# A change to a kernel

A Trainium2 kernel in raw Bass. Each change is traced through the code before it is run; then its result is given, and at the end why.

## The inputs

From the reference program:

~~~python
D_MODEL = 1024
BATCH = 1
SEQ = 256
DEPTH = 1
D_MIX = D_MODEL
CONV_WIDTH = D_MIX // 2
CONV_GROUPS = 8
CONV_K = 3
DN_WIDTH = D_MIX - CONV_WIDTH
DN_HEADS = 4
DN_HEAD_DIM = DN_WIDTH // DN_HEADS
DN_CONV_K = 4
DN_CHUNK = 64
IN_COLS = 3 * CONV_WIDTH + 4 * DN_WIDTH + 2 * DN_HEADS
MEM_LEN = 256
X_HEADS = 4
X_HEAD_DIM = D_MODEL // X_HEADS
PEER_HEADS = 8
PEER_KEYS = 128
PEER_EXPERTS = PEER_KEYS * PEER_KEYS
PEER_TOPK = 16
PEER_QDIM = 128
PEER_HALF = PEER_QDIM // 2
PEER_BLOCK = 128
EPS = 1e-6
DEPTH_2 = 2
GRID_W = 64
CTX_LEN = 256
N_MIXERS = 4
MIX_CONV = 0
MIX_POOL = 1
MIX_MLA = 2
MIX_CHUNK = 3
BRANCH = D_MODEL
CONV_WIDTH_2 = 31
POOL_WINDOWS = (2, 4, 8, 16)
POOL_GROUP = BRANCH // len(POOL_WINDOWS)
MLA_HEADS = D_MODEL // 128
MLA_NOPE = 128
MLA_ROPE = 64
MLA_V = 128
MLA_Q_RANK = 3 * D_MODEL // 8
MLA_KV_RANK = D_MODEL // 4
MLA_KVC = MLA_KV_RANK + MLA_ROPE
MLA_SCALE = (MLA_NOPE + MLA_ROPE) ** -0.5
ROPE_THETA = 10000.0
Q_BLOCK = 128
CHUNK = 128
def setup_inputs(seed=0):
    out = dict(first_inputs(seed))
    for name, value in second_inputs(seed + 1).items():
        if name != "x":
            out[name + "_2"] = value
    return out
def setup_inputs(seed=0):
    import zlib
    import numpy as np
    out = dict(_drawn_inputs(seed))
    spreads = {}
    factors = {'dn_norm': 5.277,
     'norm_x': 8.0,
     'norm_mem': 8.0,
     'norm_ffn': 15.006,
     'norm_final': 2.884,
     'norm_g_2': 3.661,
     'b_mod_2': 6.945,
     'cv_db_2': 8.0,
     'cv_ln_g_2': 7.356,
     'cv_ln_b_2': 33.805,
     'pl_scale_2': 6.447}
    for name, (base, spread) in spreads.items():
        noise = np.random.default_rng([zlib.crc32(name.encode()), seed]).standard_normal(out[name].shape)
        drawn = base * np.exp(spread * noise) if base else spread * noise
        out[name] = jnp.asarray(drawn.astype(out[name].dtype))
    for name, factor in factors.items():
        out[name] = (out[name] * factor).astype(out[name].dtype)
    return out
~~~

## The kernel

This version passes the check below. Parts that the changes do not touch are left out, as marked.

~~~python
from contextlib import ExitStack
import concourse.bass as bass
from concourse import mybir
F32 = mybir.dt.float32
U32 = mybir.dt.uint32
ALU = mybir.AluOpType
ACT = mybir.ActivationFunctionType
AX_X = mybir.AxisListType.X
P = 128
D = 1024
S = 256
KB = D // P
TT = S // P
CHUNK = 64
NH = 4
PH, TOPK, KEYS = 8, 16, 128
TAPS, DN_TAPS, CV_TAPS = 3, 4, 31
# ... lines 18 to 28 left out
CONST = {}
# ... lines 30 to 35 left out
NCONST_KEPT = CONST["count_inv"][0]
# ... lines 37 to 41 left out
CHAIN_UNITS = [["q", "k", "v", "b", "c", "h", "z", "mem_k0", "mem_k1", "mem_v0", "mix_out0", "mix_out1", "xq0", "xq1", "mem_v1",
# ... lines 43 to 45 left out
LOADS = [(t, u) for t in range(TT) for u in CHAIN_UNITS[t]] + [(2, u) for u in LAST_UNITS]
W_SLOTS = 3
LOAD_SLOT = ([i % 3 for i in range(len(CHAIN_UNITS[0]))] + [1 - i % 2 for i in range(len(CHAIN_UNITS[1]))]
             + [i % 3 for i in range(len(LAST_UNITS))])
LOAD_NO = {tu: i for i, tu in enumerate(LOADS)}
LOAD_COUNT = [LOAD_SLOT[:i + 1].count(LOAD_SLOT[i]) for i in range(len(LOADS))]
# ... lines 52 to 54 left out
LAST_BANKS = 4
LAST_PAIRS = {u: (4 if u == "grp" else 2) for u in LAST_UNITS}
FIRST_LAST = {}
_n = 0
for _u in LAST_UNITS:
    FIRST_LAST[_u] = _n
# ... lines 61 to 66 left out
for _i, _n in enumerate([f"mem_v1{h}{g}" for h in "ab" for g in range(4)]):
    FILLS[0].setdefault(35 + _i // 2, []).append((_n[:-1], int(_n[-1])))
for _i, _n in enumerate([f"{u}{g}" for u in ("c", "h", "z") for g in range(4)]):
    FILLS[1].setdefault(FILL_FROM - 1 + _i, []).append((_n[:-1], int(_n[-1])))
# ... lines 71 to 81 stand in the diff
    TILES += ["ss_x.0", "logits.0", "ss_mem.0", "ss_x.1"] if _t == 0 else ["logits.1"]
    TILES += [f"{n}.{_t}" for n in CHAIN_TILES]
    for _c in (2 * _t, 2 * _t + 1):
        TILES += ([f"wS{_c}"] if _c else []) + [f"o{_c}"] + ([f"dS{_c}"] if _c < 3 else [])
# ... lines 86 to 91 left out
ROUNDS = 2 * GROUPS
GATHERS = ROUNDS * TOPK
RING = 8
# ... lines 95 to 117 left out
def build(nc, x_t, mem_t, cols_d, c_d, const_d, small_d, keys_d, units_d, grp_d, mod_d, uv_d, out_d, dbg=None):
    with ExitStack() as ctx:
        def sb(name, shape, dt=F32):
            return ctx.enter_context(nc.sbuf_tensor(name, shape, dt))
        sems = {}
        def sem(name):
            if name not in sems:
                sems[name] = ctx.enter_context(nc.semaphore(name))
            return sems[name]
        hA = sb("hA", [P, KB, S])
        xn = sb("xn", [P, KB, S])
# ... lines 129 to 139 left out
        tiny = sb("tiny", [P, 16, NH])
# ... lines 141 to 145 left out
        ps = ctx.enter_context(nc.psum_tensor("ps", [P, 8, 512], F32))
        def col(name, i=0, n=1):
            return cols[:, COLS[name][0] + i:COLS[name][0] + i + n]
        def cst(name):
            return const[:, CONST[name][0]:CONST[name][0] + CONST[name][1]]
        ident, ones = cst("ident"), cst("ones")
        def area(first, n):
            return arena[:, first:first + n]
# ... lines 154 to 166 left out
        R = 12288
        kbe, kdec, vbeta, qdec, E, N_, NT, T_, T_T, off32, off64, intra, Y = (heads(R + 512 * i) for i in range(13))
# ... lines 169 to 192 left out
        M4 = M3 + 4096
# ... lines 194 to 208 left out
        topv, topi, topf, pab, pabf, picked = small(0), small(1, U32), small(2), small(3, U32), small(4), small(5)
        best, posn, gexp = small(6)[:, 0], small(7, U32)[:, 0], small(8)[:, 0]
        gsum = small(9)[:, 0, 0:1]
        hB = blocks(area(12288, 2048), KB)
# ... lines 213 to 219 stand in the diff
        pooled = blocks(area(18944, 2048), KB)
        count_inv = area(20992, 1024)
        sq_all = blocks(area(M3, 2048), KB)
        rms, root1, both = (area(M3 + 2048 + S * i, S).unsqueeze(1) for i in range(3))
        counts = {}
        def post(ins, name):
            counts[name] = counts.get(name, 0) + 1
            ins.then_inc(sem(name), 1)
            return counts[name]
        def signal(eng, name, n=1):
            counts[name] = counts.get(name, 0) + n
            eng.sem_inc(sem(name), n)
# ... lines 232 to 235 left out
        def need(eng, name, n=1):
            eng.wait_ge(sem(name), n)
        def tile_bank(name):
            return 4 + TILE_NO[name] % TILE_BANKS
        def tile_ps(name):
            return ps[:, tile_bank(name), :]
        def tile_heads(name):
            return blocks(tile_ps(name), NH)
        def tile_ready(eng, name):
            eng.wait_ge(sem("tiles"), TILE_NO[name] + 1)
        def tile_used(ins, name):
            ins.then_inc(sem(f"tile_free{tile_bank(name)}"), 1)
        def tile_used_wait(eng, ins, name):
            tile_used(ins, name)
            eng.wait_ge(sem(f"tile_free{tile_bank(name)}"), TILE_NO[name] // TILE_BANKS + 1)
# ... lines 251 to 258 left out
        def last_ps(p):
            return ps[:, p % LAST_BANKS, :]
        def last_ready(eng, p):
            eng.wait_ge(sem("last_pairs"), p + 1)
        def last_used_wait(eng, ins, p):
            ins.then_inc(sem(f"last_free{p % LAST_BANKS}"), 1)
            eng.wait_ge(sem(f"last_free{p % LAST_BANKS}"), p // LAST_BANKS + 1)
# ... lines 266 to 275 left out
        def _(sp):
            sp.dma_start(hA[:, :, tokens(0)], x_t[:, :, tokens(0)]).then_inc(sem("x_in0"), 16)
            sp.dma_start(cols[:], cols_d).then_inc(sem("cols_in"), 16)
# ... lines 279 to 287 stand in the diff
                    sp.wait_ge(sem("last_pairs"), FIRST_LAST[before[-1][1]] + LAST_PAIRS[before[-1][1]])
# ... lines 289 to 294 stand in the diff
                    a = UNITS.index(u)
                    sp.dma_start(wring[:, slot].rearrange("p k n -> p (k n)"),
                                 units_d[a if a < UNITS.index("grp") else a - 1]).then_inc(sem(f"w_in{slot}"), 16)
                if n == 0:
                    sp.dma_start(mem_n, mem_t).then_inc(sem("mem_in"), 16)
                if n == 2:
                    sp.dma_start(hA[:, :, tokens(1)], x_t[:, :, tokens(1)]).then_inc(sem("x_in1"), 16)
            for i in range(4):
                need(sp, "result", 2 * (i + 1))
                sp.dma_start(out_d[:, 2 * i:2 * i + 2], hB[:, 2 * i:2 * i + 2]).then_inc(sem("stored"), 16)
            sp.wait_ge(sem("stored"), 4 * 16)
        @block.gpsimd
        def _(pool):
# ... lines 308 to 312 left out
            for n in range(GATHERS):
# ... lines 314 to 316 left out
                if n >= RING:
                    pool.wait_ge(sem(f"row_free{b}"), n // RING)
                pool.indirect_dma_start(ring[b], None, uv_d, bass.IndirectOffsetOnAxis(ap=idx[:, n:n + 1], axis=0)
                                        ).then_inc(sem(f"row_in{b}"), 16)
        @block.tensor
        def _(pe):
            def tile_begin(name):
                n = TILE_NO[name]
                if n >= TILE_BANKS:
                    pe.wait_ge(sem(f"tile_free{tile_bank(name)}"), n // TILE_BANKS)
                return tile_ps(name)
            def sum_channels(name, src, width, ready=None):
                out = tile_begin(name)
                for k in range(KB):
                    if ready:
                        ready(k)
                    mm = pe.matmul(out[:, 0:width], lhsT=ones, rhs=src[:, k, :], start=(k == 0), stop=(k == KB - 1))
                post(mm, "tiles")
            def pair_begin(t, name, first_half):
                n = PAIR_NO[t, name]
                if first_half:
                    load = LOAD_NO[t, name.rstrip("ab") if name.startswith("mem") else name]
                    pe.wait_ge(sem(f"w_in{LOAD_SLOT[load]}"), 16 * LOAD_COUNT[load])
# ... lines 340 to 342 left out
            def unit(t, name, src, step, ready=None, between=None):
                w = wring[:, LOAD_SLOT[LOAD_NO[t, name]]]
                out = pair_begin(t, name, True)
                for j in range(4):
                    for k in range(KB):
                        if ready and j == 0:
                            ready(k)
                        mm = pe.matmul(out[:, j * P:(j + 1) * P], lhsT=w[:, k, j * P:(j + 1) * P], rhs=src[:, k, :],
                                       start=(k == 0), stop=(k == KB - 1))
                    if j == 1:
                        step()
                        if between:
                            between()
                post(mm, "pairs")
                step()
# ... lines 358 to 379 left out
            def four(name, lhs, rhs, transpose=False):
                out = tile_begin(name)
                for h in range(NH):
                    o = out[:, h * P:(h + 1) * P]
                    if transpose:
                        mm = pe.transpose(o, lhs(h), ident)
                    else:
                        mm = pe.matmul(o, lhsT=lhs(h), rhs=rhs(h), start=True, stop=True)
                post(mm, "tiles")
# ... lines 389 to 433 left out
            def chain(t, step):
# ... lines 435 to 442 left out
                def next_sums():
                    need(pe, "x1_squares", 1)
                    sum_channels("ss_x.1", sq_x1, P)
# ... lines 446 to 450 left out
                else:
                    need(pe, "x1_normed", 1)
                    unit(t, "q", x, step)
                if t == 0:
                    pe.wait_ge(sem("small_in"), 16)
                out = tile_begin(f"logits.{t}")
                for k in range(KB):
# ... lines 458 to 465 stand in the diff
                        post(pe.matmul(out, lhsT=ones, rhs=norm2[:, 512 * i:512 * (i + 1)], start=True, stop=True), "tiles")
                unit(t, "b", x, step, between=qk_sums)
                if t == 0:
# ... lines 469 to 487 left out
                need(pe, "NT_ready", 3 * t + 1)
                four(f"P2.{t}", lambda h: NT[:, h], lambda h: N_[:, h])
                four(f"PT2.{t}", lambda h: N_[:, h], lambda h: NT[:, h])
# ... lines 491 to 497 stand in the diff
                four(f"PT4.{t}", lambda h: N_[:, h], lambda h: NT[:, h])
# ... lines 499 to 519 stand in the diff
                need(pe, "TT_ready", 6 * t + 5)
# ... lines 521 to 527 stand in the diff
                step()
                need(pe, "TT_ready", 6 * t + 6)
                need(pe, "tokens_kv", t + 1)
                four(f"u.{t}", lambda h: T_T[:, h], lambda h: vbeta[:, h])
# ... lines 532 to 543 left out
                        post(mm, "tiles")
# ... lines 545 to 553 left out
                    post(mm, "tiles")
# ... lines 555 to 558 left out
                        post(mm, "tiles")
# ... lines 560 to 562 left out
                post(pe.matmul(out, lhsT=ones, rhs=o_norm, start=True, stop=True), "tiles")
# ... lines 564 to 585 left out
                    post(mm, "tiles")
# ... lines 587 to 593 left out
                    post(mm, "tiles")
# ... lines 595 to 606 left out
                    post(mm, "tiles")
# ... lines 608 to 624 left out
                        post(mm, "tiles")
# ... lines 626 to 646 left out
                    quarter(1, u, g)
                at[0] += 1
            chain(1, beside)
            for s in range(CHAIN_STEPS[1] - EARLY, SLOTS):
# ... lines 651 to 696 stand in the diff
            last_unit("pl_v0", xn, ready=lambda k: need(pe, "shifted", KB + k + 1))
            for n in ("pl_v1", "pl_g0", "pl_g1"):
                last_unit(n, xn)
            load = LOAD_NO[2, "grp"]
            wg = wring[:, LOAD_SLOT[load]].rearrange("p k n -> p (k n)")[:, 0:2048].rearrange("p (k n) -> p k n", k=8)
            pe.wait_ge(sem(f"w_in{LOAD_SLOT[load]}"), 16 * LOAD_COUNT[load])
            for g in range(4):
                p = FIRST_LAST["grp"] + g
                pe.wait_ge(sem(f"last_free{p % LAST_BANKS}"), p // LAST_BANKS)
# ... lines 706 to 714 left out
        def _(act):
            def go(ins, name):
                return did(act, ins, name)
            logs = [False]
            def table(of_logs):
                if of_logs and not logs[0]:
                    act.preload_act_table_set("natural_log_exp_and_others")
                logs[0] = of_logs
            def inverse_root(src, out, scale, name, tile=None):
                table(True)
                ins = act.activation(out, src, ACT.Ln, bias=cst("eps"), scale=scale)
                if tile:
                    tile_used_wait(act, ins, tile)
# ... lines 728 to 730 left out
            def gate_exp(r):
                act.wait_ge(sem("gate_arg"), r + 1)
                act.activation(gexp, gexp, ACT.Exp, accum_out=gsum).then_inc(sem("gate_exp"), 1)
# ... lines 734 to 739 left out
            def tokens_out(q):
                act.wait_ge(sem(f"row_free{(2 * TOPK * (q + 1) - 1) % RING}"), 2 * TOPK * (q + 1) // RING)
# ... lines 742 to 786 left out
            def chain(t, step):
# ... lines 788 to 791 left out
                def tile_copy(name, dst, done):
                    tile_ready(act, f"{name}.{t}")
                    tile_used_wait(act, act.copy(dst, tile_heads(f"{name}.{t}")), f"{name}.{t}")
                    signal(act, done)
                if t == 0:
# ... lines 797 to 799 left out
                    act.dma_start(const[:, CONST_FIRST:], const_d[:, CONST_FIRST:NCONST_KEPT]).then_inc(sem("const2_in"), 16)
# ... lines 801 to 825 left out
                qkv_in(1)
                if t == 0:
                    tile_ready(act, "ss_mem.0")
# ... lines 829 to 834 stand in the diff
                    go(act.activation(silu_c, silu_c, ACT.Silu), "silu_c")
                step()
                step()
# ... lines 838 to 844 left out
                for i, n in enumerate(("ss_q", "ss_k")):
                    tile_ready(act, f"{n}.{t}")
                    inverse_root(tile_ps(f"{n}.{t}"), norm2[:, 512 * i:512 * (i + 1)], 1.0, "qk_rinv", f"{n}.{t}")
# ... lines 848 to 859 stand in the diff
                step()
                need(act, "gcum", t + 1)
                go(act.activation(tiny[:, 10], tiny[:, 9], ACT.Exp), "act_step")
                go(act.activation(tiny[:, 12], tiny[:, 11], ACT.Exp), "exp_gd")
# ... lines 864 to 872 left out
                tile_copy("P2", N_, "N_ready")
                step()
                tile_ready(act, f"PT4.{t}")
                tile_copy("P4", N_, "N_ready")
                step()
                tile_copy("P8", N_, "N_ready")
                step()
                step()
                tile_copy("Y32", Y, "Y_ready")
                step()
                step()
                tile_copy("Y64", Y, "Y_ready")
# ... lines 885 to 889 left out
                for c in (2 * t, 2 * t + 1):
# ... lines 891 to 893 left out
                    tile_used_wait(act, act.copy(oT[:, :, CHUNK * (c % 2):CHUNK * (c % 2 + 1)],
# ... lines 895 to 914 left out
                for g in range(2):
                    step()
                    need(act, "att_max", 2 * t + g + 1)
                    for i in range(2):
                        h_no = 2 * g + i
                        ins = act.activation(prob[:, h_no], tile_ps(f"att_s{g}.{t}")[:, i * S:(i + 1) * S], ACT.Exp,
                                             bias=tiny[:, 14, h_no:h_no + 1], scale=float(S) ** -0.5, accum_out=tiny[:, 15, h_no:h_no + 1])
# ... lines 922 to 948 left out
                def score_copy(r, half):
# ... lines 950 to 954 left out
                    tile_used_wait(act, act.copy(dst, tile_heads(name)), name)
# ... lines 956 to 970 left out
            act.dma_start(const[:, 0:CONST_FIRST], const_d[:, 0:CONST_FIRST]).then_inc(sem("const_in"), 16)
# ... lines 972 to 996 left out
            def shifted(layer):
                for k in range(KB):
                    need(act, "unshifted", KB * layer + k + 1)
                    last = post(act.activation(xn[:, k], xn[:, k], ACT.Identity, bias=modc[:, 24 * layer + k:24 * layer + k + 1]), "shifted")
                need(act, "shifted", last)
            shifted(0)
            def gate_sigmoid(k):
                last_ready(act, FIRST_LAST["cv_ab0"] + k)
                if k >= 2:
                    need(act, "glu", k - 1)
                go(act.activation(sgb[:, k % 2], last_ps(FIRST_LAST["cv_ab0"] + k)[:, S:], ACT.Sigmoid), "sig_b")
            def gate_silu(u, i):
                p = FIRST_LAST[u] + i
                last_ready(act, p)
                last_used_wait(act, act.activation(gT[:, 2 * i:2 * i + 2, :], blocks(last_ps(p), 2), ACT.Silu), p)
                signal(act, "gT")
            def sums_root(name, out, done):
                tile_ready(act, name)
                inverse_root(tile_ps(name)[:, 0:S], out, 1.0 / D, done, name)
            table(False)
# ... lines 1017 to 1033 stand in the diff
            table(True)
            for i in range(4):
                need(act, "centred", i + 1)
                last = post(act.activation(sq_all[:, 2 * i:2 * i + 2, :], yc[:, 2 * i:2 * i + 2, :], ACT.Square), "last_squares")
            need(act, "last_squares", last)
# ... lines 1039 to 1044 stand in the diff
                need(act, "h4", 2 * (i + 1))
                if i == 0:
                    table(True)
                last = post(act.activation(sq_all[:, 2 * i:2 * i + 2, :], hA[:, 2 * i:2 * i + 2, :], ACT.Square), "last_squares")
# ... lines 1049 to 1051 left out
            for i in range(4):
                p = FIRST_LAST["pl_v0"] + i
                last_ready(act, p)
                last_used_wait(act, act.copy(vpad[:, 2 * i:2 * i + 2, 8:8 + S], blocks(last_ps(p), 2)), p)
# ... lines 1056 to 1060 left out
        def _(dve):
            V = nc.vector
            def go(ins, name="dve_step"):
                return did(dve, ins, name)
# ... lines 1065 to 1148 left out
            def slot(s):
# ... lines 1150 to 1167 left out
                if s >= 2:
                    n = BATCH * (s - 1) - 1
                    dve.wait_ge(sem(f"row_free{n % RING}"), n // RING + 1)
# ... lines 1171 to 1174 left out
            def chain(t, step):
# ... lines 1176 to 1180 left out
                    go(V.tensor_tensor(x[:, k], h[:, k], col(gain, k.start, n).unsqueeze(2).broadcast_to([P, n, P]), ALU.mult), "xn")
# ... lines 1182 to 1185 left out
                def residual(u, half, gain):
                    k = slice(4 * half, 4 * half + 4)
                    pair_ready(dve, t, u)
                    pair_used_wait(dve, V.tensor_tensor(h[:, k], blocks(pair_ps(t, u), 4), h[:, k], ALU.add), t, u)
# ... lines 1190 to 1198 left out
                    go(V.tensor_tensor(x, x, r.broadcast_to([P, KB, P]), ALU.mult), "xn")
                else:
                    go(V.tensor_copy(qkv_pad[:, :, 0:3], qkv_halo[:]), "pads")
                def qkv_conv(i):
                    need(dve, "qkv_in", 3 * t + i + 1)
                    for b in range(4 * i, 4 * i + 4, 4):
                        for tap in range(DN_TAPS):
                            for k in range(b, b + 4):
                                w = col("dn_conv_w", 12 * tap + k)
                                src = qkv_pad[:, k, tap:tap + P]
                                if tap == 0:
                                    last = post(V.tensor_scalar(qkv[:, k], src, w, None, ALU.mult), "dn_tap")
                                else:
                                    need(dve, "dn_tap", last - 3)
                                    last = post(V.scalar_tensor_tensor(out=qkv[:, k], in0=src, scalar=w, in1=qkv[:, k],
# ... lines 1214 to 1226 left out
                go(V.tensor_copy(tiny[:, 1], lg[:, 0:4]))
                tile_used_wait(dve, V.tensor_tensor(tiny[:, 3], lg[:, 4:8], col("dt_bias", 0, NH), ALU.add), f"logits.{t}")
                go(V.scalar_tensor_tensor(out=tiny[:, 4], in0=tiny[:, 3], scalar=-1.0, in1=tiny[:, 3], op0=ALU.mult, op1=ALU.max), "z_abs")
                go(V.tensor_scalar(tiny[:, 3], tiny[:, 3], 0.0, None, ALU.max))
# ... lines 1231 to 1236 stand in the diff
                if t == 0:
                    dve.wait_ge(sem("mem_in"), 16)
                    need(dve, "rinv_mem", 1)
                    for k in range(KB):
                        last = post(V.scalar_tensor_tensor(out=mem_n[:, k], in0=mem_n[:, k], scalar=col("norm_mem", k), in1=rinv_mem,
                                                           op0=ALU.mult, op1=ALU.mult), "mem_n")
                step()
                q_, k_ = qkv[:, 0:4], qkv[:, 4:8]
                need(dve, "qk_rinv", 2 * t + 2)
# ... lines 1246 to 1256 stand in the diff
                def mask(name):
                    return cst(name).unsqueeze(1).broadcast_to([P, NH, P])
                step()
                tile_ready(dve, f"gcum.{t}")
                go(V.tensor_copy(tiny[:, 9], tile_ps(f"gcum.{t}")[:, 0:4]))
                tile_used_wait(dve, V.tensor_tensor(tiny[:, 11], tile_ps(f"gcum.{t}")[:, 4:8], tiny[:, 9], ALU.subtract), f"gcum.{t}")
                signal(dve, "gcum")
                need(dve, "egB", t + 1)
                tile_used_wait(dve, V.tensor_tensor(E, tile_heads(f"gB.{t}"), each(tiny[:, 9]), ALU.subtract), f"gB.{t}")
# ... lines 1266 to 1274 left out
                tile_used_wait(dve, V.tensor_tensor(kdec, tile_heads(f"ktok.{t}"), each(egd), ALU.mult), f"ktok.{t}")
                tile_ready(dve, f"vtok.{t}")
                tile_used_wait(dve, V.tensor_tensor(vbeta, tile_heads(f"vtok.{t}"), each(beta), ALU.mult), f"vtok.{t}")
# ... lines 1278 to 1281 left out
                tile_used_wait(dve, V.tensor_tensor(Y, tile_heads(f"KK.{t}"), E, ALU.mult), f"KK.{t}")
                go(V.tensor_tensor(Y, Y, each(beta), ALU.mult))
                go(V.scalar_tensor_tensor(out=N_, in0=Y, scalar=-1.0, in1=mask("strict16"), op0=ALU.mult, op1=ALU.mult), "N16")
                go(V.tensor_tensor(E, E, mask("causal"), ALU.mult))
                tile_ready(dve, f"QK.{t}")
# ... lines 1287 to 1293 stand in the diff
                signal(dve, "TT_ready")
                def next_power(n):
                    tile_ready(dve, f"PT{n}.{t}")
                    tile_used_wait(dve, V.tensor_copy(NT, tile_heads(f"PT{n}.{t}")), f"PT{n}.{t}")
                    signal(dve, "NT_ready")
                def gather_up(name, dst, op, done):
                    tile_used_wait(dve, V.tensor_tensor(dst, dst, tile_heads(f"{name}.{t}"), op), f"{name}.{t}")
                    signal(dve, done)
                step()
                next_power(2)
# ... lines 1304 to 1322 stand in the diff
                gather_up("T32", T_, ALU.subtract, "T_ready")
                step()
                step()
                tile_ready(dve, f"TT64.{t}")
                gather_up("TT64", T_T, ALU.subtract, "TT_ready")
                step()
                def short_conv():
                    need(dve, "bT", t + 1)
                    for i in range(TAPS):
                        for b in range(4):
                            src, w = hc_pad[:, b, i:i + P], col("conv_w", 4 * i + b)
                            if i == 0:
                                last = post(V.tensor_scalar(yT[:, b], src, w, None, ALU.mult), "c_tap")
                            else:
                                need(dve, "c_tap", last - 3)
                                last = post(V.scalar_tensor_tensor(out=yT[:, b], in0=src, scalar=w, in1=yT[:, b],
# ... lines 1339 to 1343 left out
                for c in (2 * t, 2 * t + 1):
# ... lines 1345 to 1348 left out
                    if c:
                        tile_ready(dve, f"wS{c}")
                        tile_used_wait(dve, V.tensor_tensor(v_new[rows], u_tok[rows], tile_heads(f"wS{c}")[rows], ALU.subtract), f"wS{c}")
# ... lines 1352 to 1357 left out
                    if c < 3:
                        tile_ready(dve, f"dS{c}")
                        if c:
                            tile_used_wait(dve, V.tensor_tensor(S_st, S_aged, tile_heads(f"dS{c}"), ALU.add), f"dS{c}")
                        else:
                            tile_used_wait(dve, V.tensor_copy(S_st, tile_heads("dS0")), "dS0")
# ... lines 1364 to 1423 left out
                go(V.tensor_tensor(x, x, r.broadcast_to([P, KB, P]), ALU.mult), "xn")
# ... lines 1425 to 1462 left out
            def norm_mod(src, gain, by):
                for k in range(KB):
                    last = post(V.scalar_tensor_tensor(out=xn[:, k], in0=src[:, k], scalar=gain[:, k:k + 1], in1=by,
# ... lines 1466 to 1476 left out
            for k in range(KB):
                last = post(V.scalar_tensor_tensor(out=hB[:, k], in0=hA[:, k], scalar=col("norm_final", k), in1=root1[:, 0],
                                                   op0=ALU.mult, op1=ALU.mult), "h3")
            need(dve, "h3", last)
            def glu(k):
                p = FIRST_LAST["cv_ab0"] + k
                need(dve, "sig_b", k + 1)
                last_used_wait(dve, V.tensor_tensor(ypad[:, k, 15:15 + S], last_ps(p)[:, 0:S], sgb[:, k % 2], ALU.mult), p)
# ... lines 1485 to 1494 stand in the diff
                        last = post(V.tensor_scalar(acc, x, w, None, ALU.mult), "tap")
                    else:
                        need(dve, "tap", last - 1)
# ... lines 1498 to 1521 stand in the diff
                yi = yc[:, 2 * i:2 * i + 2]
                last = post(V.tensor_tensor(yi, yi, rms.broadcast_to([P, 2, S]), ALU.subtract), "centred")
            need(dve, "centred", last)
# ... lines 1525 to 1532 stand in the diff
                for i in range(4):
                    p = FIRST_LAST[unit0] + i
                    last_ready(dve, p)
                    for j in range(2):
                        k = 2 * i + j
                        ins = V.scalar_tensor_tensor(out=dst[:, k], in0=last_ps(p)[:, j * S:(j + 1) * S],
# ... lines 1539 to 1550 left out
            dve.wait_ge(sem("count_in"), 16)
            for g in range(4):
# ... lines 1553 to 1560 left out
                first = 8 - w // 2
# ... lines 1562 to 1565 left out
            for g in range(4):
# ... lines 1567 to 1569 left out
                for j in range(2):
                    k = 2 * g + j
                    ins = V.scalar_tensor_tensor(out=ycn[:, k], in0=last_ps(p)[:, j * S:(j + 1) * S], scalar=col("pl_scale", k),
# ... lines 1573 to 1579 left out
def kernel(**inputs):
# ... lines 1581 to 1589 left out
    def unit(w, c=None):
        return w.reshape(KB, P, 512).transpose(1, 0, 2).reshape(P, KB * 512)
    w_in = a["w_in"][0]
# ... lines 1593 to 1646 left out
~~~

## The check

Each version is built for the chip and then run in the instruction-level simulator with its race detector on. The run must end, and the outputs must be finite and agree with the reference within bounds. A version can fail by a data race, a semaphore race, a deadlock, NaN or inf, wrong values, a read of memory that it has not written, or a refusal by the build. The simulator fills memory that was never written with NaN and refuses most reads of bytes that still belong to an earlier tile.

## Change 1, to the kernel above

~~~diff
--- before.py
+++ after.py
@@ -71,11 +71,12 @@
 FILLED = [{s + 1: [u for u, g in f if g == 3] for s, f in FILLS[t].items()} for t in range(TT)]
 MOD_CHUNKS = 24
 MOD_BUFFERS = 4
-MOD_STEP = {**{s: 1 for s in range(12, 26)}, **{s: 2 for s in range(27, 35)}, **{s: 1 for s in range(35, 41)},
-            **{s: 2 for s in range(41, 47)}}
+MOD_STEP = {**{s: 1 for s in (10, 11, 12, 13, 14, 16, 17)}, 15: 2, **{s: 2 for s in range(18, 26)}, **{s: 1 for s in range(27, 35)},
+            **{s: 1 for s in range(37, 40)}, **{s: 2 for s in range(41, 47)}}
+assert sum(MOD_STEP.values()) == 2 * MOD_CHUNKS
 TILE_BANKS = 3
 CHAIN_TILES = (["ss_q", "ss_k", "gcum", "gB", "ktok", "vtok", "KK", "QK", "NT"]
-               + ["P2", "PT2", "T2", "TT2", "P4", "PT4", "T4", "TT4", "P8", "T8", "TT8", "Y32", "T32", "TT32", "Y64", "TT64"]
+               + ["P2", "PT2", "TT2", "P4", "PT4", "TT4", "P8", "TT8", "Y32", "T16", "T32", "TT32", "Y64", "TT64"]
                + ["intraT", "u", "wT"])
 TILES = []
 for _t in range(TT):
@@ -213,7 +214,7 @@
         ypad = area(0, 8 * 286).rearrange("p (b t) -> p b t", b=KB)
         sgb = blocks(area(2304, 512), 2)
         odd_taps = area(2816, S)
-        tap_diag = area(M4, CV_TAPS * P).rearrange("p (a c) -> p a c", a=CV_TAPS)
+        tap_diag = [area(a, CV_TAPS * P).rearrange("p (a c) -> p a c", a=CV_TAPS) for a in (M4, 14336)]
         yc, gT, ycn = (blocks(area(5120 + 2048 * i, 2048), KB) for i in range(3))
         vpad = area(14336, 8 * 272).rearrange("p (b t) -> p b t", b=KB)
         win = [area(16512 + 544 * i, 544).rearrange("p (b t) -> p b t", b=2) for i in range(4)]
@@ -279,9 +280,10 @@
             for n, (t, u) in enumerate(LOADS):
                 slot = LOAD_SLOT[n]
                 before = [LOADS[i] for i in range(n) if LOAD_SLOT[i] == slot]
+                if (t, u) == (2, "cv_ab0"):
+                    sp.wait_ge(sem(f"row_in{RING - 1}"), 16 * (GATHERS // RING))
                 if (t, u) == (2, "cv_ab2"):
                     sp.wait_ge(sem("chain_done"), TT)
-                    sp.dma_start(count_inv, const_d[:, NCONST_KEPT:]).then_inc(sem("count_in"), 16)
                     sp.wait_ge(sem("row_free6"), GATHERS // RING)
                     sp.wait_ge(sem("row_free7"), GATHERS // RING)
                 elif before and before[-1][0] == 2:
@@ -289,6 +291,8 @@
                 elif before:
                     b, v = before[-1]
                     sp.wait_ge(sem("pairs"), PAIR_NO[b, v + "b" if v.startswith("mem") else v] + 1)
+                if u == "cv_g0":
+                    sp.dma_start(count_inv, const_d[:, NCONST_KEPT:]).then_inc(sem("count_in"), 16)
                 if u == "grp":
                     sp.dma_start(wring[:, slot, 0:4, :].rearrange("p k n -> p (k n)"), grp_d).then_inc(sem(f"w_in{slot}"), 16)
                 else:
@@ -458,8 +462,10 @@
                     mm = pe.matmul(out[:, 0:8], lhsT=x[:, k, :], rhs=small_w[:, k, :], start=(k == 0), stop=(k == KB - 1))
                 post(mm, "tiles")
                 unit(t, "k", x, step, between=None if t else memory_sums)
-                unit(t, "v", x, step, between=None if t else next_sums)
+                unit(t, "v", x, step)
                 def qk_sums():
+                    if t == 0:
+                        next_sums()
                     for i, n in enumerate(("ss_q", "ss_k")):
                         need(pe, "qk_squares", 2 * t + i + 1)
                         out = tile_begin(f"{n}.{t}")
@@ -491,7 +497,6 @@
                 step()
                 need(pe, "N_ready", 3 * t + 1)
                 need(pe, "TT_ready", 6 * t + 1)
-                four(f"T2.{t}", lambda h: T_T[:, h], lambda h: N_[:, h])
                 four(f"TT2.{t}", lambda h: N_[:, h], lambda h: T_T[:, h])
                 need(pe, "NT_ready", 3 * t + 2)
                 four(f"P4.{t}", lambda h: NT[:, h], lambda h: N_[:, h])
@@ -499,21 +504,20 @@
                 step()
                 need(pe, "N_ready", 3 * t + 2)
                 need(pe, "TT_ready", 6 * t + 2)
-                four(f"T4.{t}", lambda h: T_T[:, h], lambda h: N_[:, h])
                 four(f"TT4.{t}", lambda h: N_[:, h], lambda h: T_T[:, h])
                 need(pe, "NT_ready", 3 * t + 3)
                 four(f"P8.{t}", lambda h: NT[:, h], lambda h: N_[:, h])
                 step()
                 need(pe, "N_ready", 3 * t + 3)
                 need(pe, "TT_ready", 6 * t + 3)
-                four(f"T8.{t}", lambda h: T_T[:, h], lambda h: N_[:, h])
                 four(f"TT8.{t}", lambda h: N_[:, h], lambda h: T_T[:, h])
                 step()
                 need(pe, "TT_ready", 6 * t + 4)
                 four(f"Y32.{t}", lambda h: off32[:, h], lambda h: T_T[:, h])
+                four(f"T16.{t}", lambda h: T_T[:, h], None, transpose=True)
                 step()
                 need(pe, "Y_ready", 2 * t + 1)
-                need(pe, "T_ready", 5 * t + 4)
+                need(pe, "T_ready", 2 * t + 1)
                 four(f"T32.{t}", lambda h: Y[:, h], lambda h: T_[:, h])
                 four(f"TT32.{t}", lambda h: T_[:, h], lambda h: Y[:, h])
                 step()
@@ -521,7 +525,7 @@
                 four(f"Y64.{t}", lambda h: off64[:, h], lambda h: T_T[:, h])
                 step()
                 need(pe, "Y_ready", 2 * t + 2)
-                need(pe, "T_ready", 5 * t + 5)
+                need(pe, "T_ready", 2 * t + 2)
                 four(f"TT64.{t}", lambda h: T_[:, h], lambda h: Y[:, h])
                 need(pe, "intra", t + 1)
                 four(f"intraT.{t}", lambda h: intra[:, h], None, transpose=True)
@@ -651,46 +655,52 @@
                 slot(s)
             tokens_back(GROUPS - 1)
             h3_sums(1)
-            def last_unit(u, rhs, ready=None, between=None):
+            def last_half(u, i, rhs, ready=None, between=None):
                 load = LOAD_NO[2, u]
                 w = wring[:, LOAD_SLOT[load]]
-                pe.wait_ge(sem(f"w_in{LOAD_SLOT[load]}"), 16 * LOAD_COUNT[load])
+                p = FIRST_LAST[u] + i
+                if i == 0:
+                    pe.wait_ge(sem(f"w_in{LOAD_SLOT[load]}"), 16 * LOAD_COUNT[load])
+                if p >= LAST_BANKS:
+                    pe.wait_ge(sem(f"last_free{p % LAST_BANKS}"), p // LAST_BANKS)
+                out = last_ps(p)
+                for j in range(2):
+                    if j and between:
+                        between()
+                    for k in range(KB):
+                        if ready and i == 0 and j == 0:
+                            ready(k)
+                        mm = pe.matmul(out[:, j * S:(j + 1) * S], lhsT=w[:, k, (2 * i + j) * P:(2 * i + j + 1) * P],
+                                       rhs=rhs[:, k, :], start=(k == 0), stop=(k == KB - 1))
+                post(mm, "last_pairs")
+            def last_unit(u, rhs, ready=None):
                 for i in range(2):
-                    if i and between:
-                        between()
-                    p = FIRST_LAST[u] + i
-                    if p >= LAST_BANKS:
-                        pe.wait_ge(sem(f"last_free{p % LAST_BANKS}"), p // LAST_BANKS)
-                    out = last_ps(p)
-                    for j in range(2):
-                        for k in range(KB):
-                            if ready and i == 0 and j == 0:
-                                ready(k)
-                            mm = pe.matmul(out[:, j * S:(j + 1) * S], lhsT=w[:, k, (2 * i + j) * P:(2 * i + j + 1) * P],
-                                           rhs=rhs[:, k, :], start=(k == 0), stop=(k == KB - 1))
-                    post(mm, "last_pairs")
+                    last_half(u, i, rhs, ready)
             def squared(n):
                 return lambda k: need(pe, "last_squares", 4 * n + k // 2 + 1) if k % 2 == 0 else None
             for i in range(4):
                 last_unit(f"cv_ab{i}", xn, ready=(lambda k: need(pe, "shifted", k + 1)) if i == 0 else None)
             last_unit("cv_g0", xn)
-            need(pe, "tap_diag", CV_TAPS)
-            need(pe, "glu", 1)
-            for tap in range(CV_TAPS):
-                mm = pe.matmul(ps[:, 7, 0:S], lhsT=tap_diag[:, tap, :], rhs=ypad[:, 0, tap:tap + S], start=(tap == 0), stop=(tap == CV_TAPS - 1))
-            post(mm, "conv_sums")
-            def mean_of(order):
-                for k in order:
-                    if k:
-                        need(pe, "conv_dve", k)
-                    else:
-                        need(pe, "conv_pe", 1)
-                    mm = pe.matmul(tile_ps("mean")[:, 0:S], lhsT=ones, rhs=yc[:, k, :], start=(k == 0), stop=(k == KB - 1))
-                return mm
+            last_half("cv_g1", 0, xn)
+            for i, (b, first, n) in enumerate(((7, 0, S), (6, P, P))):
+                need(pe, "tap_diag", CV_TAPS * (i + 1))
+                need(pe, "glu", b + 1)
+                out = tile_begin("ss_m1")[:, 0:n] if i else ps[:, 7, 0:n]
+                for tap in range(CV_TAPS):
+                    mm = pe.matmul(out, lhsT=tap_diag[i][:, tap, :], rhs=ypad[:, b, first + tap:first + tap + n],
+                                   start=(tap == 0), stop=(tap == CV_TAPS - 1))
+                post(mm, "conv_sums")
             tile_begin("mean")
-            last_unit("cv_g1", xn, between=lambda: mean_of(range(KB - 1)))
-            post(mean_of((KB - 1,)), "tiles")
-            sum_channels("var", sq_all, S, squared(0))
+            for k in (0, 1, 2, 3, 4, 5, 7, 6):
+                if k == 7:
+                    need(pe, "conv_pe", 1)
+                else:
+                    need(pe, "conv_dve", k + 1)
+                if k == 6:
+                    need(pe, "conv_pe", 2)
+                mm = pe.matmul(tile_ps("mean")[:, 0:S], lhsT=ones, rhs=yc[:, k, :], start=(k == 0), stop=(k == 6))
+            post(mm, "tiles")
+            last_half("cv_g1", 1, xn, between=lambda: sum_channels("var", sq_all, S, squared(0)))
             last_unit("cv_out0", ycn, ready=lambda k: need(pe, "cv_y", k + 1))
             last_unit("cv_out1", ycn)
             sum_channels("ss_m1", sq_all, S, squared(1))
@@ -829,6 +839,13 @@
                     inverse_root(tile_ps("ss_mem.0")[:, 0:S], rinv_mem, 1.0 / D, "rinv_mem", "ss_mem.0")
                     act.wait_ge(sem("x_in1"), 16)
                     go(act.activation(sq_x1, hA[:, :, tokens(1)], ACT.Square), "x1_squares")
+                table(True)
+                need(act, "z_abs", t + 1)
+                go(act.activation(tiny[:, 2], tiny[:, 1], ACT.Exp, scale=-1.0), "act_step")
+                go(act.activation(tiny[:, 5], tiny[:, 4], ACT.Exp, scale=-1.0), "act_step")
+                if t == 0:
+                    go(act.activation(tiny[:, 6], col("a_log", 0, NH), ACT.Exp), "act_step")
+                go(act.activation(tiny[:, 5], tiny[:, 5], ACT.Ln, bias=cst("one")), "ln_z")
                 qkv_silu(0)
                 if t == 0:
                     act.wait_ge(sem("c_in"), 16)
@@ -848,12 +865,6 @@
                 if t == 0:
                     tile_ready(act, "ss_x.1")
                     inverse_root(tile_ps("ss_x.1")[:, 0:P], rinv[:, 0, tokens(1)], 1.0 / D, "rinv_x1", "ss_x.1")
-                need(act, "z_abs", t + 1)
-                go(act.activation(tiny[:, 2], tiny[:, 1], ACT.Exp, scale=-1.0), "act_step")
-                go(act.activation(tiny[:, 5], tiny[:, 4], ACT.Exp, scale=-1.0), "act_step")
-                if t == 0:
-                    go(act.activation(tiny[:, 6], col("a_log", 0, NH), ACT.Exp), "act_step")
-                go(act.activation(tiny[:, 5], tiny[:, 5], ACT.Ln, bias=cst("one")), "ln_z")
                 pair_ready(act, t, "b")
                 pair_used_wait(act, act.copy(bT, blocks(pair_ps(t, "b"), 4)), t, "b")
                 signal(act, "bT")
@@ -1017,17 +1028,19 @@
             go(act.activation(warm[:], cst("one"), ACT.Sigmoid), "warm")
             gate_sigmoid(0)
             gate_sigmoid(1)
-            for tap in range(CV_TAPS):
-                last = post(act.activation(tap_diag[:, tap], ident, ACT.Copy, scale=col("cv_dw", 8 * tap)), "tap_diag")
-                if tap in (3, 12, 21):
-                    gate_sigmoid(2 + tap // 9)
-            for k in range(5, KB):
-                gate_sigmoid(k)
+            for i, b in enumerate((7, 6)):
+                for tap in range(CV_TAPS):
+                    post(act.activation(tap_diag[i][:, tap], ident, ACT.Copy, scale=col("cv_dw", 8 * tap + b)), "tap_diag")
+                    if tap % 10 == 3 and 2 + 4 * i + tap // 10 < KB:
+                        gate_sigmoid(2 + 4 * i + tap // 10)
+                if i == 0:
+                    gate_sigmoid(5)
+            for i in range(3):
+                gate_silu("cv_g0", i)
             act.wait_ge(sem("conv_sums"), 1)
-            go(act.activation(yc[:, 0], ps[:, 7, 0:S], ACT.Identity, bias=col("cv_db", 0)), "conv_pe")
-            gate_silu("cv_g0", 0)
-            for i in range(1, 4):
-                gate_silu("cv_g0", i)
+            go(act.activation(yc[:, 7], ps[:, 7, 0:S], ACT.Identity, bias=col("cv_db", 7)), "conv_pe")
+            act.wait_ge(sem("conv_sums"), 2)
+            go(act.activation(yc[:, 6, P:S], tile_ps("ss_m1")[:, 0:P], ACT.Identity, bias=col("cv_db", 6)), "conv_pe")
             tile_ready(act, "mean")
             tile_used_wait(act, act.activation(rms[:, 0], tile_ps("mean")[:, 0:S], ACT.Copy, scale=1.0 / D), "mean")
             signal(act, "mean_sb", 1)
@@ -1039,6 +1052,8 @@
             sums_root("var", rms[:, 0], "last_root")
             table(False)
             for k in range(KB):
+                if k == 5:
+                    gate_silu("cv_g0", 3)
                 need(act, "standard", k + 1)
                 go(act.activation(ycn[:, k], ycn[:, k], ACT.Silu, bias=col("ln_b", k), scale=col("ln_g", k)), "ln_silu")
             for i in range(4):
@@ -1231,6 +1246,11 @@
                 step()
                 step()
                 qkv_conv(1)
+                need(dve, "ln_z", t + 1)
+                go(V.tensor_scalar(tiny[:, 2], tiny[:, 2], 1.0, None, ALU.add))
+                go(V.reciprocal(tiny[:, 2], tiny[:, 2]))
+                go(V.tensor_tensor(tiny[:, 7], tiny[:, 3], tiny[:, 5], ALU.add))
+                go(V.scalar_tensor_tensor(out=tiny[:, 8], in0=tiny[:, 7], scalar=-1.0, in1=tiny[:, 6], op0=ALU.mult, op1=ALU.mult), "g")
                 step()
                 step()
                 qkv_conv(2)
@@ -1246,11 +1266,6 @@
                 go(V.tensor_tensor(k_, k_, blocks(norm2[:, 512:1024], 4), ALU.mult), "qk_normed")
                 go(V.scalar_tensor_tensor(out=q_, in0=q_, scalar=float(P) ** -0.5, in1=blocks(norm2[:, 0:512], 4),
                                           op0=ALU.mult, op1=ALU.mult), "qk_normed")
-                need(dve, "ln_z", t + 1)
-                go(V.tensor_scalar(tiny[:, 2], tiny[:, 2], 1.0, None, ALU.add))
-                go(V.reciprocal(tiny[:, 2], tiny[:, 2]))
-                go(V.tensor_tensor(tiny[:, 7], tiny[:, 3], tiny[:, 5], ALU.add))
-                go(V.scalar_tensor_tensor(out=tiny[:, 8], in0=tiny[:, 7], scalar=-1.0, in1=tiny[:, 6], op0=ALU.mult, op1=ALU.mult), "g")
                 beta, eg, egd = tiny[:, 2], tiny[:, 10], tiny[:, 12]
                 def each(v):
                     return v.unsqueeze(2).broadcast_to([P, NH, P])
@@ -1287,7 +1302,6 @@
                 tile_used_wait(dve, V.tensor_tensor(intra, tile_heads(f"QK.{t}"), E, ALU.mult), f"QK.{t}")
                 signal(dve, "intra")
                 step()
-                go(V.tensor_tensor(T_, N_, mask("ident"), ALU.add), "T_ready")
                 tile_ready(dve, f"NT.{t}")
                 go(V.tensor_copy(NT, tile_heads(f"NT.{t}")), "NT_ready")
                 tile_used_wait(dve, V.tensor_tensor(T_T, tile_heads(f"NT.{t}"), mask("ident"), ALU.add), f"NT.{t}")
@@ -1304,19 +1318,19 @@
                 go(V.tensor_tensor(off32, Y, mask("off32"), ALU.mult))
                 step()
                 tile_ready(dve, f"TT2.{t}")
-                gather_up("T2", T_, ALU.add, "T_ready")
                 gather_up("TT2", T_T, ALU.add, "TT_ready")
                 next_power(4)
                 go(V.tensor_tensor(off64, Y, mask("off64"), ALU.mult))
                 step()
                 tile_ready(dve, f"TT4.{t}")
                 gather_up("TT4", T_T, ALU.add, "TT_ready")
-                gather_up("T4", T_, ALU.add, "T_ready")
                 step()
                 tile_ready(dve, f"TT8.{t}")
                 gather_up("TT8", T_T, ALU.add, "TT_ready")
-                gather_up("T8", T_, ALU.add, "T_ready")
-                step()
+                step()
+                tile_ready(dve, f"T16.{t}")
+                tile_used_wait(dve, V.tensor_copy(T_, tile_heads(f"T16.{t}")), f"T16.{t}")
+                signal(dve, "T_ready")
                 step()
                 tile_ready(dve, f"TT32.{t}")
                 gather_up("TT32", T_T, ALU.subtract, "TT_ready")
@@ -1485,10 +1499,11 @@
                 signal(dve, "glu", 1)
             def conv_taps(b, first=0, end=CV_TAPS):
                 last = counts.get("tap", 0)
+                n = P if b == 6 else S
                 for tap in range(first, end):
                     w = col("cv_dw", 8 * tap + b)
-                    x = ypad[:, b, tap:tap + S]
-                    acc = odd_taps if tap % 2 else yc[:, b]
+                    x = ypad[:, b, tap:tap + n]
+                    acc = odd_taps[:, 0:n] if tap % 2 else yc[:, b, 0:n]
                     if tap == 0:
                         last = post(V.tensor_scalar(acc, x, w, col("cv_db", b), ALU.mult, ALU.add), "tap")
                     elif tap == 1:
@@ -1498,24 +1513,15 @@
                         last = post(V.scalar_tensor_tensor(out=acc, in0=x, scalar=w, in1=acc, op0=ALU.mult, op1=ALU.add), "tap")
                 if end == CV_TAPS:
                     need(dve, "tap", last)
-                    go(V.tensor_tensor(yc[:, b], yc[:, b], odd_taps, ALU.add), "conv_dve")
+                    go(V.tensor_tensor(yc[:, b, 0:n], yc[:, b, 0:n], odd_taps[:, 0:n], ALU.add), "conv_dve")
             go(V.memset(ypad[:, :, 0:15], 0.0))
             go(V.memset(ypad[:, :, 15 + S:], 0.0))
-            glu(0)
-            glu(1)
-            conv_taps(1, 0, 16)
-            glu(2)
-            conv_taps(1, 16)
-            glu(3)
-            conv_taps(2, 0, 16)
-            glu(4)
-            conv_taps(2, 16)
-            glu(5)
-            conv_taps(3, 0, 16)
-            glu(6)
-            conv_taps(3, 16)
-            glu(7)
-            for b in range(4, KB):
+            for b in range(4):
+                glu(2 * b)
+                conv_taps(b, 0, 16)
+                glu(2 * b + 1)
+                conv_taps(b, 16)
+            for b in range(4, KB - 1):
                 conv_taps(b)
             need(dve, "mean_sb")
             for i in range(4):
@@ -1525,8 +1531,10 @@
             need(dve, "last_root", 3)
             for k in range(KB):
                 post(V.tensor_tensor(ycn[:, k], yc[:, k], rms[:, 0], ALU.mult), "standard")
-            need(dve, "gT", 4)
+            need(dve, "gT", 3)
             for k in range(KB):
+                if k == 6:
+                    need(dve, "gT", 4)
                 need(dve, "ln_silu", k + 1)
                 post(V.tensor_tensor(ycn[:, k], ycn[:, k], gT[:, k], ALU.mult), "cv_y")
             def gated_residual(unit0, src, dst, layer, name):
~~~

### Trace

1. The diff, in order.
- `MOD_STEP`: same names, new step distribution, plus an assert on the sum.
- `CHAIN_TILES`: T2, T4, T8 removed; T16 added after Y32, so tile numbers shift.
- `tap_diag`: two areas, M4 and 14336, 3968 columns each.
- SP: `cv_ab0` waits `row_in7`; the `count_inv` load moves to `cv_g0`.
- PE chain: `next_sums` moves from v to b; T2/T4/T8 go, T16 comes; `T_ready` thresholds change.
- PE tail: `last_half`; convolution of block 7 into bank 7 and of half of block 6 into the bank of `ss_m1`; mean in a new order; var inside `cv_g1`.
- ACT: the z exponentials and `ln_z` move earlier; two diagonal sets; `gate_silu` spread out.
- DVE: the `ln_z` consumer moves earlier; T_ copied from T16; `conv_taps` on blocks 0 to 6, with block 6 only 128 wide; `gT` waits split.

2. `MOD_STEP` sum. Seven ones make 7, step 15 gives 9, eight twos give 25, steps 27 to 34 give 33, steps 37 to 39 give 36, six twos give 48. That equals `2 * MOD_CHUNKS`, so the assert holds. Cumulative counts now reach an odd value before a step of two (5 before step 15, 9 before step 18). The consumer of these numbers is left out, so this is not judged.

3. Is PE tile order equal to list order? PE issues P2, PT2, TT2, P4, PT4, TT4, P8, TT8, Y32, T16, T32, TT32, Y64, TT64, intraT: the list. For t=0 PE gives logits, ss_mem (in k), then ss_x.1 ahead of ss_q and ss_k inside b; the list says `"logits.0", "ss_mem.0", "ss_x.1"`, then ss_q. Equal.

4. Can three banks deadlock? With P8 = i: T16 = i+3 waits for P8, freed by ACT; T32 = i+4 waits for TT8, freed by DVE before T16; TT32 = i+5 waits for Y32, whose ACT copy also raises `Y_ready`. ss_x.1 is tile 3 and gcum tile 6. ACT frees ss_q and ss_k, then ss_x.1, and none of these waits on gcum. No cycle.

5. T_ values and counts. `TT_ready` per t: NT, TT2, TT4, TT8, TT32, TT64, so TT8 is 6t+4, which PE waits for before T16. T16 transposes T_T, giving T_ complete through the fourth factor. `T_ready` rises by T16 and T32: 2t+1 and 2t+2, the thresholds used. The transpose writes fp32 by `ident`, legal into PSUM. DVE rewrites T_T only after `tile_ready(TT32)`, later than T16 and Y32 on PE, and the Trainium skill's TensorE page has matmuls completing in program order. T_ is overwritten for t=1 after DVE has already waited for TT64 of t=0. Closed.

6. Does a removed reader of N_ open a race? N_ is rewritten by the P4 copy after `tile_ready(PT4)`, and by P8 after its tile; TT2 and TT4 precede those tiles on PE. Closed. DVE steps remain two between TT8 and TT32, and T16 sits after the first.

7. The `ln_z` move. ACT needs `z_abs` t+1; DVE raises it before its two steps and `qkv_conv(1)`. ACT has completed `qkv_in(1)` by then, so `qkv_conv(1)` is not starved, and DVE's `need(dve, "ln_z", t + 1)` follows it. ACT between `z_abs` and `ln_z` waits only on its own ops. `col("a_log")` is covered: DVE used `dt_bias` of the same load before `z_abs`. `cst("one")` depends on a constant layout left out; eps was already read by ACT. For t=1 the writes to tiny 2 and 5 follow `z_abs` 2, which DVE issues after its t=0 uses. The hidden step counts before it are not visible.

8. `next_sums` reads `sq_x1` later. Formerly the v pair's post ordered that read before ACT's third `qkv_in`; now it is not. Does anything written after that alias `sq_x1`? Its definition is left out. `norm2` is written only after ss_q, which PE issues after ss_x.1. The rest stays open.

9. SP. `row_in7` reaches 16*(GATHERS//RING) when the last gather lands. All t=1 loads are already issued, and the printed waits of the gathers are on `row_free`, so no load behind the wait feeds them. `cv_ab0` then still takes the pairs wait. `count_inv` now comes after the `chain_done` wait of `cv_ab2` in SP's program, and `count_in` still gates DVE. Closed.

10. `tap_diag[1]` is 14336 to 18304. hB ends at 14336; pooled starts at 18944; yc, gT, ycn end at 11264. vpad and win lie inside. Does PE finish reading first? The vpad data copies follow pl_v0; conv_sums 2 leads to conv_pe 2, mean and `mean_sb`, so later DVE and ACT work is ordered. Earlier chain tiles there were read by PE before cv_ab0, and ACT begins after `last_ready`. Closed except for M4's hidden number.

11. Sigmoids. i=0: taps 3, 13, 23 give k=2, 3, 4, then 5. i=1: taps 3, 13 give 6, 7; tap 23 gives 8, excluded. DVE: b=0 takes glu 0, 1; b=1 takes 2, 3; b=3 takes 6, 7. `gate_sigmoid(7)` needs glu 6, available before block 3's later taps. conv b uses glu b, always done. No cycle.

12. PE banks: pairs 8, 9, 10 wait for glu 4, 5, 6; conv 7 waits for glu 8 and 31 diagonals; conv 6 for 62. Pair 11 waits for glu 7. ACT reaches `gate_silu` 0 to 2 only after all sigmoids, and needs pairs 8 to 10, which PE posts before the convolutions. Closed.

13. The bank of `ss_m1`. PE order is mean, var, ss_m1, so they take three different banks. `tile_begin("ss_m1")` waits for the tile three earlier, before mean. No release is posted for the borrowed use, yet the real ss_m1 write follows PE's `need(pe, "conv_pe", 2)`, after ACT's read. Counters stay right because `conv_sums` is used, not `tiles`. ACT reads bank 7 while PE writes another bank. Closed.

14. Mean. k=0..5 wait `conv_dve` 1..6; k=7 `conv_pe` 1; k=6 `conv_dve` 7 and `conv_pe` 2. DVE makes seven `conv_dve`. start at k=0, stop at k=6, the last. Block 6: DVE columns 0 to 127 from ypad tap onward, PE from 128+tap, each adding `cv_db` once. The full block is covered.

15. Var inside `cv_g1` half 1: j=0's group has stopped, var uses another bank, then j=1. Var needs squares, which need centring and the mean, already posted. ACT's `gate_silu(3)` at k=5 needs pair 11, posted after j=1, which waits on nothing more. DVE's `gT` 3 covers k=0 to 5, and `gT` 4 comes before k=6. cv_out1's pair 15 waits for pair 11's release. Closed. The pl_v0 load into slot 2 waits for both halves of `cv_g1`.

16. Weighing. Every printed count, bank and buffer agrees. The riskiest new access is the early use of the ss_m1 bank, closed by `need(pe, "conv_pe", 2)`; the residual risk is hidden aliasing of `sq_x1` and the hidden use of `MOD_STEP`. The forecast is a pass; if it fails, a data race on `sq_x1` is the likeliest form.

Verdict before the run: it passes the check (chance of passing: 75 in 100).

### Result

The version passed the check. It also gave the right result on a Trainium2 chip.

## Why change 1 passed

A near version failed with a data race:

~~~text
PsumBankConflict: PSUM bank conflict (core 0): Activation READ(ps) and the earlier PE WRITE(ps) both use PSUM bank 7, partitions 0-31, and nothing orders them: the earlier instruction is PE instruction #3111 and engine Activation is only synchronized with PE instructions through #3101.
Prior Instruction I-4960 :  PE Matmult out=[dt.float32@ps_set+3840:[[4096, 128], [1, 128]]] in=[dt.float32@arena_set+1853:[[34308, 128], [1, 128]], dt.float32@arena_set+15488:[[34308, 128], [1, 128]]] start_tensor_calc=False stop_tensor_calc=False tile_size=(128, 128) tile_position=(0, 0) 
[cut]
~~~

From that version to this one:

~~~diff
--- before.py
+++ after.py
@@ -686,6 +686,7 @@
                 need(pe, "tap_diag", CV_TAPS * (i + 1))
                 need(pe, "glu", b + 1)
+                out = tile_begin("ss_m1")[:, 0:n] if i else ps[:, 7, 0:n]
                 for tap in range(CV_TAPS):
-                    mm = pe.matmul(ps[:, 7, S * i:S * i + n], lhsT=tap_diag[i][:, tap, :], rhs=ypad[:, b, first + tap:first + tap + n],
+                    mm = pe.matmul(out, lhsT=tap_diag[i][:, tap, :], rhs=ypad[:, b, first + tap:first + tap + n],
                                    start=(tap == 0), stop=(tap == CV_TAPS - 1))
                 post(mm, "conv_sums")
@@ -1040,5 +1041,5 @@
             go(act.activation(yc[:, 7], ps[:, 7, 0:S], ACT.Identity, bias=col("cv_db", 7)), "conv_pe")
             act.wait_ge(sem("conv_sums"), 2)
-            go(act.activation(yc[:, 6, P:S], ps[:, 7, S:S + P], ACT.Identity, bias=col("cv_db", 6)), "conv_pe")
+            go(act.activation(yc[:, 6, P:S], tile_ps("ss_m1")[:, 0:P], ACT.Identity, bias=col("cv_db", 6)), "conv_pe")
             tile_ready(act, "mean")
             tile_used_wait(act, act.activation(rms[:, 0], tile_ps("mean")[:, 0:S], ACT.Copy, scale=1.0 / D), "mean")
~~~

The easiest place to break is the two convolutions that PE runs back to back. ACT waits only for `conv_sums` 1 before reading `ps[:, 7, 0:S]`, while PE goes straight on to block 6.

The near version wrote block 6 at `ps[:, 7, S * i:S * i + n]`. The message's PE write is at 3840 = 7·512 + 256, bank 7, columns from 256. Its operands fit tap 9 of block 6: 15488 = 14336 + 9·128, and 1853 = 6·286 + 128 + 9. ACT's read is likely the block 7 activation. It was ordered only through #3101, which fits the last tap of block 7. Disjoint columns do not help: the message checks by bank and partitions, and the Trainium skill's PSUM page says any pairing of two engines on one bank and quadrant at the same time collides.

Here `out = tile_begin("ss_m1")[:, 0:n] if i else ps[:, 7, 0:n]` puts block 6 in a tile bank, `4 + TILE_NO[name] % TILE_BANKS`, which is 4 to 6 and never 7. `tile_begin` waits for that bank's previous release. ACT waits for `conv_sums` 2 before reading it. PE needs `conv_pe` 2 before the last mean matmul, ahead of the real `ss_m1` sums.

The trace in hindsight. Step 13 decided it: ACT reads bank 7 while PE writes another bank, and `conv_pe` 2 protects the later reuse.

Step 10 has one false statement, "vpad and win lie inside". The second diagonal set ends at 14336 + 3968 = 18304, but `win` ends at 16512 + 4·544 = 18688, 384 columns past it. They overlap, and the verdict is unaffected. Step 8 is also wrong that `norm2` is written only after ss_q: PE's ss_q and ss_k matmuls take `norm2` as `rhs` after waiting for `qk_squares`, so it was already written before them, and the order of that write against PE's read of `sq_x1` rests on unprinted lines.

Steps 2, 7, 8 and 10 left doubts on unprinted lines: the `MOD_STEP` consumer, hidden step counts, `sq_x1` aliasing and M4. Steps 13 and 15 also rest on the unprinted tails of `TILES` and `LAST_UNITS`. The simulator pass shows no failure from these in the checked run, and the chip gave the right result too.

To carry over. When a second accumulation is issued while another engine may still read the first one's result, check that it has a different PSUM bank or quadrant, or an ordering wait, because disjoint columns of one bank and quadrant still conflict. For a borrowed tile bank, check its earlier release and the wait that separates the borrowed read from the tile's real write.
